# Projection order of the first half, and when the later sample blocks' inputs enter the shared x1 slots, in a fused encoder kernel

A Trainium2 kernel in Tile, reviewed for correctness before it was run.

## The reference

~~~python
import jax, jax.numpy as jnp
from jax import lax
import numpy as np
D_MODEL = 1024
BATCH = 1
SEQ = 256
DEPTH = 1
DEC_BATCH = 1
DEC_SEQ = 2048
PAST_LEN = 128
D_MIX = D_MODEL
HEAD_DIM = 64
N_Q_HEADS = (D_MIX // 2) // HEAD_DIM
N_KV_HEADS = 2
Q_PER_KV = N_Q_HEADS // N_KV_HEADS
D_ATTN = N_Q_HEADS * HEAD_DIM
D_KV = N_KV_HEADS * HEAD_DIM
D_LRU = D_MIX - D_ATTN
N_LRU_BLOCKS = 8
LRU_BLOCK = D_LRU // N_LRU_BLOCKS
LRU_C = 8.0
CONV_W = 4
CONV_PAD = (2, 1)
D_IN = D_ATTN + 2 * D_KV + 2 * D_LRU
D_FF = 4 * D_MODEL
GRID_W = 64
ROPE_HALF = HEAD_DIM // 2
ROPE_THETA = 10000.0
Q_BLOCK = 128
EPS = 1e-6
kernel_name = "hymba_rglru_axial_gqa_encoder"
def rms_norm(x, g):
    xf = x.astype(jnp.float32)
    var = jnp.mean(xf * xf, axis=-1, keepdims=True)
    return (xf * lax.rsqrt(var + EPS) * g.astype(jnp.float32)).astype(x.dtype)
def axial_rope_tables(seq_len):
    rows = seq_len // GRID_W
    row_ids = jnp.repeat(jnp.arange(rows), GRID_W).astype(jnp.float32)
    col_ids = jnp.tile(jnp.arange(GRID_W), rows).astype(jnp.float32)
    inv_freq = ROPE_THETA ** (-jnp.arange(0, ROPE_HALF, 2, dtype=jnp.float32) / ROPE_HALF)
    ang_r = row_ids[:, None, None] * inv_freq
    ang_c = col_ids[:, None, None] * inv_freq
    return (jnp.cos(ang_r), jnp.sin(ang_r), jnp.cos(ang_c), jnp.sin(ang_c))
def _rotate_half(x, cos, sin):
    x1, x2 = jnp.split(x, 2, axis=-1)
    return jnp.concatenate([x1 * cos - x2 * sin, x2 * cos + x1 * sin], axis=-1)
def apply_axial_rope(x, tables):
    cos_r, sin_r, cos_c, sin_c = tables
    xf = x.astype(jnp.float32)
    x_row, x_col = jnp.split(xf, 2, axis=-1)
    out = jnp.concatenate([_rotate_half(x_row, cos_r, sin_r), _rotate_half(x_col, cos_c, sin_c)], axis=-1)
    return out.astype(x.dtype)
def bidir_gqa(q, k, v):
    B, S = q.shape[0], q.shape[1]
    n_blk = S // Q_BLOCK
    qb = (q * (HEAD_DIM ** -0.5)).reshape(B, n_blk, Q_BLOCK, N_KV_HEADS, Q_PER_KV, HEAD_DIM)
    qb = qb.transpose(1, 0, 2, 3, 4, 5)
    def one_block(q_blk):
        s = jnp.einsum('bqkgd,bskd->bkgqs', q_blk, k, preferred_element_type=jnp.float32)
        p = jax.nn.softmax(s, axis=-1).astype(v.dtype)
        return jnp.einsum('bkgqs,bskd->bqkgd', p, v)
    o = lax.map(one_block, qb)
    return o.transpose(1, 0, 2, 3, 4, 5).reshape(B, S, D_ATTN)
def centred_depthwise_conv(x, w, b):
    y = lax.conv_general_dilated(
        x, w.astype(x.dtype)[:, None, :], window_strides=(1,), padding=[CONV_PAD],
        dimension_numbers=('NWC', 'WIO', 'NWC'), feature_group_count=x.shape[-1])
    return y + b.astype(x.dtype)
def _linear_combine(left, right):
    a1, b1 = left
    a2, b2 = right
    return a1 * a2, a2 * b1 + b2
def rglru_scan(x, wa, ba, wx, bx, lam, reverse):
    B, S = x.shape[0], x.shape[1]
    xg = x.reshape(B, S, N_LRU_BLOCKS, LRU_BLOCK)
    r = jax.nn.sigmoid((jnp.einsum('bsnc,ncd->bsnd', xg, wa).reshape(B, S, D_LRU) + ba).astype(jnp.float32))
    i = jax.nn.sigmoid((jnp.einsum('bsnc,ncd->bsnd', xg, wx).reshape(B, S, D_LRU) + bx).astype(jnp.float32))
    log_a = -LRU_C * jax.nn.softplus(-lam.astype(jnp.float32)) * r
    a = jnp.exp(log_a)
    u = jnp.sqrt(-jnp.expm1(2.0 * log_a)) * (i * x.astype(jnp.float32))
    _, h = lax.associative_scan(_linear_combine, (a, u), axis=1, reverse=reverse)
    return h
def recurrent_group(x_br, y_br, conv_w, conv_b, lru_wa, lru_ba, lru_wx, lru_bx, lru_lambda):
    xc = centred_depthwise_conv(x_br, conv_w, conv_b)
    h_fwd = rglru_scan(xc, lru_wa[0], lru_ba[0], lru_wx[0], lru_bx[0], lru_lambda[0], False)
    h_bwd = rglru_scan(xc, lru_wa[1], lru_ba[1], lru_wx[1], lru_bx[1], lru_lambda[1], True)
    return ((h_fwd + h_bwd) * jax.nn.gelu(y_br.astype(jnp.float32))).astype(x_br.dtype)
def encoder_layer(x, norm_mix_g, w_in, q_norm_g, k_norm_g, conv_w, conv_b, lru_wa, lru_ba,
                  lru_wx, lru_bx, lru_lambda, w_out, norm_mlp_g, w_up, w_down):
    B, S = x.shape[0], x.shape[1]
    h = rms_norm(x, norm_mix_g)
    proj = h @ w_in
    splits = [D_ATTN, D_ATTN + D_KV, D_ATTN + 2 * D_KV, D_ATTN + 2 * D_KV + D_LRU]
    q, k, v, x_br, y_br = jnp.split(proj, splits, axis=-1)
    q = rms_norm(q.reshape(B, S, N_Q_HEADS, HEAD_DIM), q_norm_g)
    k = rms_norm(k.reshape(B, S, N_KV_HEADS, HEAD_DIM), k_norm_g)
    v = v.reshape(B, S, N_KV_HEADS, HEAD_DIM)
    tables = axial_rope_tables(S)
    attn = bidir_gqa(apply_axial_rope(q, tables), apply_axial_rope(k, tables), v)
    rec = recurrent_group(x_br, y_br, conv_w, conv_b, lru_wa, lru_ba, lru_wx, lru_bx, lru_lambda)
    x = x + jnp.concatenate([attn, rec], axis=-1) @ w_out
    h = rms_norm(x, norm_mlp_g)
    x = x + jnp.square(jax.nn.relu(h @ w_up)) @ w_down
    return x
def encoder_trunk(x, norm_mix_g, w_in, q_norm_g, k_norm_g, conv_w, conv_b, lru_wa, lru_ba,
                  lru_wx, lru_bx, lru_lambda, w_out, norm_mlp_g, w_up, w_down, norm_final_g):
    for l in range(DEPTH):
        x = encoder_layer(x, norm_mix_g[l], w_in[l], q_norm_g[l], k_norm_g[l], conv_w[l], conv_b[l],
                          lru_wa[l], lru_ba[l], lru_wx[l], lru_bx[l], lru_lambda[l], w_out[l],
                          norm_mlp_g[l], w_up[l], w_down[l])
    return rms_norm(x, norm_final_g)
def setup_inputs(seed: int = 0) -> dict:
    key = jax.random.key(seed)
    ks = jax.random.split(key, 20)
    f32 = jnp.float32
    def nrm(k, shape, scale):
        return jax.random.normal(k, shape, f32) * scale
    a0 = jax.random.uniform(ks[12], (DEPTH, 2, D_LRU), f32, minval=0.9, maxval=0.999)
    return {
        "x_prompt": nrm(ks[0], (BATCH, SEQ, D_MODEL), 1.0),
        "x_sample": nrm(ks[1], (DEC_BATCH, DEC_SEQ, D_MODEL), 1.0),
        "norm_mix_g": 1.0 + nrm(ks[2], (DEPTH, D_MODEL), 0.02),
        "w_in": nrm(ks[3], (DEPTH, D_MODEL, D_IN), D_MODEL ** -0.5),
        "q_norm_g": 1.0 + nrm(ks[4], (DEPTH, HEAD_DIM), 0.02),
        "k_norm_g": 1.0 + nrm(ks[5], (DEPTH, HEAD_DIM), 0.02),
        "conv_w": nrm(ks[6], (DEPTH, CONV_W, D_LRU), CONV_W ** -0.5),
        "conv_b": nrm(ks[7], (DEPTH, D_LRU), 0.01),
        "lru_wa": nrm(ks[8], (DEPTH, 2, N_LRU_BLOCKS, LRU_BLOCK, LRU_BLOCK), LRU_BLOCK ** -0.5),
        "lru_ba": nrm(ks[9], (DEPTH, 2, D_LRU), 0.01),
        "lru_wx": nrm(ks[10], (DEPTH, 2, N_LRU_BLOCKS, LRU_BLOCK, LRU_BLOCK), LRU_BLOCK ** -0.5),
        "lru_bx": nrm(ks[11], (DEPTH, 2, D_LRU), 0.01),
        "lru_lambda": jnp.log(a0) - jnp.log1p(-a0),
        "w_out": nrm(ks[13], (DEPTH, D_MIX, D_MODEL), D_MIX ** -0.5),
        "norm_mlp_g": 1.0 + nrm(ks[14], (DEPTH, D_MODEL), 0.02),
        "w_up": nrm(ks[15], (DEPTH, D_MODEL, D_FF), D_MODEL ** -0.5),
        "w_down": nrm(ks[16], (DEPTH, D_FF, D_MODEL), D_FF ** -0.5),
        "norm_final_g": 1.0 + nrm(ks[17], (D_MODEL,), 0.02),
    }
def reference(x_prompt, x_sample, norm_mix_g, w_in, q_norm_g, k_norm_g, conv_w, conv_b, lru_wa,
              lru_ba, lru_wx, lru_bx, lru_lambda, w_out, norm_mlp_g, w_up, w_down, norm_final_g):
    y_prompt = encoder_trunk(x_prompt, norm_mix_g, w_in, q_norm_g, k_norm_g, conv_w, conv_b, lru_wa,
                             lru_ba, lru_wx, lru_bx, lru_lambda, w_out, norm_mlp_g, w_up, w_down,
                             norm_final_g)
    y_sample = encoder_trunk(x_sample, norm_mix_g, w_in, q_norm_g, k_norm_g, conv_w, conv_b, lru_wa,
                             lru_ba, lru_wx, lru_bx, lru_lambda, w_out, norm_mlp_g, w_up, w_down,
                             norm_final_g)
    return (y_prompt, y_sample)
_drawn_inputs = setup_inputs
def setup_inputs(seed=0):
    import zlib
    import numpy as np
    out = dict(_drawn_inputs(seed))
    spreads = {}
    factors = {'norm_mix_g': 4.647,
     'q_norm_g': 8.0,
     'k_norm_g': 8.0,
     'lru_ba': 36.691,
     'lru_bx': 33.948,
     'norm_mlp_g': 10.885,
     'norm_final_g': 8.213,
     'conv_b': 6.241}
    for name, (base, spread) in spreads.items():
        noise = np.random.default_rng([zlib.crc32(name.encode()), seed]).standard_normal(out[name].shape)
        drawn = base * np.exp(spread * noise) if base else spread * noise
        out[name] = __import__('jax').numpy.asarray(drawn.astype(out[name].dtype))
    for name, factor in factors.items():
        out[name] = (out[name] * factor).astype(out[name].dtype)
    return out
~~~

## The kernel before

This version deadlocked:

~~~text
DeadlockException: Deadlock detected!
Tile x_2799 (needed by I-2807, InstDMACopy from kernel.py::233) is waiting for a slot of tag 'xa' of pool 'x1' (bufs=8); all of that tag's slots are held by hp_348, hp_349, hp_350, hp_351, hp_352, hp_353, hp_354, hp_355.
Tile wgh_1562 (needed by I-1563, InstActivation from kernel.py::353) is waiting for a slot of tag 'wgh' (without tag= or offset=, a tile's tag is its name) of pool 'c1' (bufs=2); all of that tag's slots are held by wgh_1227, wgh_893.
Tile xc_1848 (needed by I-1854, InstActivation from kernel.py::438) is waiting for a slot of tag 'xc' (without tag= or offset=, a tile's tag is its name) of pool 'lru' (bufs=1); all of that tag's slots are held by xc_1550.
Tile qh_1699 (needed by I-1700, InstActivation from kernel.py::412) is waiting for a slot of tag 'xh' of pool 'sl1' (bufs=2); all of that tag's slots are held by xh_1572, xh_1592.
Tile xb_3468 (needed by I-3469, InstTensorCopy from kernel.py::659) is waiting for a slot of tag 'xb' (without tag= or offset=, a tile's tag is its name) of pool 'lru' (bufs=2); all of that tag's slots are held by xb_1759, xb_2900.
Tile x_2504 (needed by I-2512, InstDMACopy from kernel.py::233) is waiting for a slot of tag 'xb' of pool 'x1' (bufs=8); all of that tag's slots are held by k_p_2067, q_p_1271, q_p_648, x_2503, xb_p_1101, xb_p_1436, xb_p_1831, xb_p_767.
[cut]
~~~

Parts that the change does not touch are left out, as marked.

~~~python
import itertools
import math
from contextlib import ExitStack
import numpy as np
import concourse.bass as bass
import concourse.tile as tile
from concourse import mybir
from concourse._compat import with_exitstack
from concourse.masks import make_identity
F32 = mybir.dt.float32
FR = mybir.dt.float32r
AF = mybir.ActivationFunctionType
ALU = mybir.AluOpType
AX = mybir.AxisListType
PSUM = bass.MemoryType.PSUM
P = 128
D = 1024
KC = D // P
SEQ = 256
DEC = 2048
T = SEQ + DEC
NT = 512
EPS = 1e-6
NFF = 32
G = 4
NG = NFF // G
RAW_AT = 11
EVERY = 5
LRU_EVERY = 1
EVAC = 300
ORDER_S = [0, 6, 1, 7, 2, 8, 3, 9, 4, 5, 10, 11, 12, 13]
ORDER_T = [6, 4, 5, 7, 0, 1, 8, 2, 3, 9, 10, 11, 12, 13]
AHEAD = [4, 3, 3]
WBUFS = [3, 3, 3]
POOL_SUB = 3
PA_AT = 2
PA_END = 12
SWAP16 = [(i + 16) % 32 for i in range(32)]
V_GMIX, V_GMLP, V_GFIN = 0, 8, 16
V_QG, V_QGS, V_KG, V_KGS = 24, 25, 26, 27
V_CW, V_CB = 28, 44
V_BA, V_BX, V_LAM = 48, 56, 64
NV = 72
def f32(ap):
    return ap.bitcast(F32)
class Ticks:
    def __init__(self):
        self.active = []
    def spawn(self, g):
        self.active.append(g)
        return g
    def tick(self):
        for g in list(self.active):
            if next(g, self) is self:
                self.active.remove(g)
    def drain(self):
        while self.active:
            self.tick()
@with_exitstack
def trunk(ctx, tc, xT, w_in, w_out, w_up, w_down, vecs, wa, wx, cos, sin, outT):
    nc = tc.nc
    mm = nc.tensor.matmul
    act = nc.scalar.activation
    tt = nc.vector.tensor_tensor
    stt = nc.vector.scalar_tensor_tensor
    ts = nc.vector.tensor_scalar
    gtt = nc.gpsimd.tensor_tensor
# ... lines 68 to 70 left out
    def loadr(out, src):
        load(f32(out), src)
    ticks = Ticks()
    tick, spawn = ticks.tick, ticks.spawn
    const = ctx.enter_context(tc.tile_pool(name="const", bufs=1))
    dram = ctx.enter_context(tc.tile_pool(name="dram", bufs=1, space=bass.MemoryType.DRAM))
    def dtile(shape, name):
        return dram.tile(shape, F32, name=name, tag=name)
    def ctile(shape, name, dt=F32):
        return const.tile(shape, dt, name=name, tag=name)
# ... lines 81 to 90 left out
    segs = [("p", 0, SEQ)] + [(f"s{i}", SEQ + NT * i, NT) for i in range(4)]
    k_d = {r: dtile([2, P, n], f"k_d{r}") for r, n in (("p", SEQ), ("s", DEC))}
    v_d = {r: dtile([P, n // P, 2, P], f"v_d{r}") for r, n in (("p", SEQ), ("s", DEC))}
    q_d = {r: dtile([4, 2, P, n], f"q_d{r}") for r, _, n in segs}
    a_d = {r: dtile([4, 2, P, n], f"a_d{r}") for r, _, n in segs}
    r_d = {r: dtile([4, 2, P, n], f"r_d{r}") for r, n in (("p", SEQ), ("s", DEC))}
# ... lines 97 to 99 left out
    class WStream:
# ... lines 101 to 107 left out
        def _tile(self, tag, dt, i):
            return self.pool.tile([P, 512], dt, tag=tag, name=f"{tag}_{i}", bufs=self.bufs[tag])
        def load(self, end):
            while self.at[0] < end:
                i = self.at[0]
                hi, _, first = self.saved[i]
                if first or hi is None:
                    self.f[i] = self._tile("wf", F32, i)
                    load(self.f[i], self.srcs[i])
                self.at[0] += 1
        def advance(self, now):
            self.load(min(now + self.ahead[0], len(self.srcs)))
            for st, a in list(enumerate(self.ahead))[1:]:
                while self.at[st] < min(now + a, len(self.srcs)):
                    i = self.at[st]
                    if i in self.kept:
# ... lines 124 to 161 left out
    def rsqrt_newton(ps, r, w, mul):
# ... lines 163 to 165 left out
        stt(out=r, in0=w, scalar=3.0, in1=r, op0=ALU.subtract, op1=ALU.mult)
    order_s, order_t = ORDER_S, ORDER_T
    keys = [("i", m, e) for m in order_s + order_t for e in range(2)]
    n1 = len(keys)
# ... lines 170 to 174 left out
    for key in keys:
# ... lines 176 to 184 left out
        if first:
            scratch[key] = [dtile([P, 512], f"w{t}_d{len(scratch)}") if t == "l" or key[0] == "i" else None
                            for t in ("h", "l")]
        saved.append((*scratch[key], first))
    nb = (len(srcs) - n1) // len(segs)
    wp = ctx.enter_context(tc.tile_pool(name="w", bufs=1))
    ws = WStream(wp, srcs, saved, AHEAD, WBUFS, lambda i: nc.vector.tensor_copy if i < 6 else nc.scalar.copy,
                 lambda i: gtt if n1 <= i < n1 + nb and i % POOL_SUB else tt)
    ps_m = ctx.enter_context(tc.tile_pool(name="psm", bufs=1, space=PSUM))
    banks = [itertools.cycle(("m0", "m1", "m2"))]
    def mm_tile(name):
        return ps_m.tile([P, NT], F32, tag=next(banks[0]), name=name)
# ... lines 197 to 205 left out
    def load_keys(r, k1, k2, o, n):
        for k, i in ((k1[0:64], 0), (k1[64:128], 1), (k2[0:64], 0)):
            loadr(k[:, :, o:o + n], k_d[r][i, :, o:o + n].rearrange("(a p) n -> p a n", a=2))
    def load_cat(r, t0, n, up):
        cat = []
        for i in range(4):
            c4 = up.tile([P, G, n], FR, tag=f"u{i % 2}", name=f"cat{i}")
# ... lines 213 to 216 left out
    with ExitStack() as c1:
        hp = c1.enter_context(tc.tile_pool(name="h1", bufs=2))
        cp = c1.enter_context(tc.tile_pool(name="c1", bufs=1))
        xs_ = right.enter_context(ExitStack())
        xp = xs_.enter_context(tc.tile_pool(name="x1", bufs=KC, side="right"))
        sb = c1.enter_context(tc.tile_pool(name="s1", bufs=1))
        sl = c1.enter_context(tc.tile_pool(name="sl1", bufs=2))
        lr = c1.enter_context(tc.tile_pool(name="lru", bufs=1))
        ps_a = c1.enter_context(tc.tile_pool(name="psa1", bufs=1, space=PSUM))
        ps_g = c1.enter_context(tc.tile_pool(name="psg1", bufs=3, space=PSUM))
        ones_h = cp.tile([P, P], F32, name="ones_h")
        nc.vector.memset(ones_h, 0.0)
        nc.vector.memset(ones_h[0:64, 0:64], 1.0 / 64)
        nc.vector.memset(ones_h[64:128, 64:128], 1.0 / 64)
        def load_x(t0, n, xs):
            for k in range(KC):
                load(xs[k], xT[k * P:(k + 1) * P, t0:t0 + n])
            return xs
        def x_tiles(tag):
            return [xp.tile([P, NT], F32, tag=tag, name="x") for _ in range(KC)]
        def split(xs, hh, hl):
            for k in range(KC):
                act(hh[k], xs[k], AF.Identity, scale=vcol(V_GMIX + k))
                stt(out=hl[k], in0=xs[k], scalar=vcol(V_GMIX + k), in1=f32(hh[k]), op0=ALU.mult, op1=ALU.subtract)
                if k % 2:
                    yield
        def squares(xs, n):
            acc = sb.tile([P, NT], F32, tag="acc", name="acc")
            for k in range(KC):
                if k == 0:
                    act(acc[:, :n], xs[k], AF.Square)
                else:
                    s = sb.tile([P, NT], F32, tag="b", name="sq", bufs=3)
                    act(s[:, :n], xs[k], AF.Square)
                    gtt(acc[:, :n], acc[:, :n], s[:, :n], op=ALU.add)
                if k % 2:
                    yield
            return acc
        def roots(acc, n, r):
            ps = ps_a.tile([P, 2, NT], F32, tag="st", name="ps_n")
            mm(ps[:, 0, :n], ones_d, acc[:, :n], start=True, stop=True)
            yield
            w = sb.tile([P, NT], F32, tag="b", name="w1", bufs=3)
# ... lines 260 to 262 left out
        def r_tile():
            return sb.tile([P, NT], F32, tag="r1", name="r1", bufs=2)
        def h_tiles():
            hs = [hp.tile([P, KC, NT], FR, tag=t, name=t) for t in ("hh", "hl")]
            return [[h[:, k, :] for k in range(KC)] for h in hs]
        LW = 1026
        sets = []
        h_p = [[], []]
        for i in range(2):
            for _ in range(KC // 2):
                t = xp.tile([P, NT], FR, tag="xa", name="hp")
                h_p[i] += [t[:, :SEQ], t[:, SEQ:]]
        h_s, r_s = [], []
        r_p = sb.tile([P, SEQ], F32, tag="rp", name="rp")
        xs_p = []
        for _ in range(2):
            t = sb.tile([P, 1024], F32, tag="a", name="x_p", bufs=2)
# ... lines 280 to 285 left out
        for tag in ("xc", "af", "ab", "vf"):
            t = lr.tile([P, LW], F32, tag=tag, name="x1")
            xs1 += [t[:, :NT], t[:, NT:2 * NT]]
        load_x(SEQ + NT, NT, xs1)
        def start():
            yield from split(xs_p, *h_p)
            ws.advance(0)
            acc = yield from squares(xs_p, SEQ)
            h = h_tiles()
            yield from split(xs0, *h)
            h_s.append(h)
            yield from roots(acc, SEQ, r_p)
            h = h_tiles()
            yield from split(xs1, *h)
            h_s.append(h)
            for xs in (xs0, xs1):
                acc = yield from squares(xs, NT)
                r_s.append(r_tile())
                yield from roots(acc, NT, r_s[-1])
        for _ in start():
            pass
        CUT = 1022
# ... lines 308 to 331 left out
        ts(hba, vec[:, V_BA:V_BA + 16], 0.5, None, op0=ALU.mult)
        qkg = ctile([P, 4], "qkg")
        ts(qkg[:, 0:2], vec[:, V_QG:V_QG + 2], -0.0625, None, op0=ALU.mult)
        ts(qkg[:, 2:4], vec[:, V_KG:V_KG + 2], -0.5, None, op0=ALU.mult)
        ts(gfin, vec[:, V_GFIN:V_GFIN + 8], -0.5, None, op0=ALU.mult)
        g_d = [[dtile([P, 512], f"g{t}_d{c}") for t in "hl"] for c in range(4)]
        gate_split = set()
        def load_gates(c):
            if c in gate_split:
                parts = [cp.tile([P, 2, 2, P], FR, tag=t, name=t, bufs=2) for t in ("wgh", "wgl")]
# ... lines 342 to 345 left out
            wgf = sl.tile([P, 512], F32, tag="gz", name="wgf", bufs=2).rearrange("p (g d n) -> p g d n", g=2, d=2)
# ... lines 347 to 351 left out
            wgh = cp.tile([P, 2, 2, P], FR, tag="wgh", name="wgh", bufs=2)
            act(wgh, wgf, AF.Copy)
            wgl = cp.tile([P, 2, 2, P], FR, tag="wgl", name="wgl", bufs=2)
# ... lines 355 to 358 left out
        def project(i, h, n):
            ps = mm_tile("ps_in")
            for k in range(KC):
                mm3(ps[:, :n], *ws[2 * i + k // 4, k % 4], h[0][k], h[1][k], k == 0, k == KC - 1)
                if k == 3:
                    tick()
            tick()
            return ps
        def do_gelu(dst, n, ps, r):
            y = sl.tile([P, NT], F32, tag="gy", name="gy", bufs=2)
            z = sl.tile([P, NT], F32, tag="gz", name="gz", bufs=2)
# ... lines 370 to 378 left out
        def do_qk(qs, g, m, pos, outs):
            ps = ps_a.tile([P, 2, NT], F32, tag="st", name="ps_q")
            w = qs[0].shape[1]
            pf = ps.rearrange("p a n -> p (a n)")[:, :w * len(qs)]
            for i, qq in enumerate(qs):
                s = sb.tile([P, NT], F32, tag="b", name="qs", bufs=3)
# ... lines 385 to 387 left out
            r = sb.tile([P, 1024], F32, tag="r", name="rq")
            act(r[:, :w * len(qs)], pf, AF.Abs_reciprocal_sqrt, bias=eps)
            for i, qq in enumerate(qs):
                sw = sb.tile([P, NT], F32, tag="b", name="qsw", bufs=3)
                nc.vector.stream_shuffle(sw[:, :w], qq, SWAP16)
                p0, pw = pos + (w * i if m > SEQ else 0), min(m, w)
                ct = sb.tile([P, NT], F32, tag="ct", name="ct")
                sn = sb.tile([P, NT], F32, tag="sn", name="sn")
# ... lines 396 to 402 left out
                t = sb.tile([P, NT], F32, tag="b", name="wq", bufs=3)
# ... lines 404 to 409 left out
                for o, ww, dh, dl in outs[i]:
                    qh = sl.tile([P, NT], FR, tag="xh", name="qh", bufs=2)
                    act(qh[:, :ww], qq[:, o:o + ww], AF.Copy)
                    ql = sl.tile([P, NT], FR, tag="xl", name="ql", bufs=2)
# ... lines 414 to 417 left out
        def do_v(r, t0, n, ps, root):
            v = sl.tile([P, NT], F32, tag="gy", name="v", bufs=2)
            evac(v[:, :n], ps[:, :n], root)
            yield
            pt = ps_g.tile([P, NT], F32, tag="g", name="pt")
# ... lines 423 to 426 left out
            for o in range(0, n // P, 2):
                vt = sl.tile([P, NT], FR, tag="xh", name="vt", bufs=2)
# ... lines 429 to 436 left out
        def lru_gates(gates, xb, xc, gt, o, m, c):
# ... lines 438 to 441 left out
            xh = sl.tile([P, NT], FR, tag="xh", name="xh", bufs=2)
            act(xh[:, :m], xc[:, o:o + m], AF.Copy)
            xl = sl.tile([P, NT], FR, tag="xl", name="xl", bufs=2)
            gtt(xl[:, :m], xc[:, o:o + m], f32(xh[:, :m]), op=ALU.subtract)
            yield
            for d in range(2):
                for g in range(2):
                    ps = ps_g.tile([P, NT], F32, tag="g", name="ps_g")
# ... lines 450 to 453 left out
        gate_w = {}
        convs = {}
        def lru(pieces, groups, w, done, gen):
            xc, af, ab, vf, vb = [lr.tile([P, LW], F32, tag=t, name=t) for t in ("xc", "af", "ab", "vf", "vb")]
            s2 = lr.tile([P, 2, LW], F32, tag="s2", name="s2")
            sf, sb_ = s2[:, 0, :], s2[:, 1, :]
            left = {}
            for (xb, o, m, c) in pieces:
                if c not in gate_w:
                    while any(g in ticks.active for g in left.get(c - 2, ())):
                        yield
                    gate_w[c] = load_gates(c)
                g = lru_gates(gate_w[c], xb, xc, [[af, ab], [vf, vb]], o, m, c)
                next(g)
                convs[gen] -= 1
                left.setdefault(c, []).append(spawn(g))
                yield
            while any(g in ticks.active for l in left.values() for g in l):
                yield
            for (a, s, v, d) in ((af, sf, vf, 0), (ab, sb_, vb, 1)):
# ... lines 474 to 488 left out
        def lru_prompt(xb):
            done = []
            yield from lru([(xb[c], SEQ * c, SEQ, c) for c in range(4)],
                           [(SEQ * c, SEQ, c, None) for c in range(4)], 4 * SEQ, done, 0)
            while len(gelus["p"]) < 4 or any(g in ticks.active for g in gelus["p"]):
                yield
            for c in range(4):
                ge = sb.tile([P, NT], F32, tag="b", name="ge", bufs=3)
# ... lines 497 to 499 left out
        def lru_sample(c, xb, hf, gen):
# ... lines 501 to 504 left out
            done = []
            yield from lru([(xb[:, o - t0:], o - t0, m, c) for o, m in mine],
                           [(0, n, c, cfw[:, c:c + 1] if hf else None)], n, done, gen)
            if hf == 0:
# ... lines 509 to 511 left out
        def lru_out(pool, dst, ge, ab, ub, hf, init):
# ... lines 513 to 516 left out
            rh = pool.tile([P, NT], FR, tag="xh", name="rh", bufs=2)
            act(rh[:, :w], hf, AF.Copy)
            rl = pool.tile([P, NT], FR, tag="xl", name="rl", bufs=2)
# ... lines 520 to 522 left out
        def attention_p(heads):
            def xa(name, dt=FR):
                return xp.tile([P, NT], dt, tag="xa", name=name)
            k1, k2, vv = [xp.tile([P, NT], FR, tag="xb", name=t) for t in ("k1p", "k2p", "vvp")]
# ... lines 527 to 532 left out
            for j in heads:
                o_sb = xp.tile([P, NT], F32, tag="xb", name="osbp")
                accs = []
                for kv in range(2):
# ... lines 537 to 539 left out
                    for t, i in ((qd[0:64], 0), (qd[64:128], 0), (ql[0:64], 1)):
                        loadr(t.rearrange("p (j n) -> p j n", j=2), q_d["p"][j:j + 2, i, rows, :].rearrange("j p n -> p j n"))
                    yield
                    mx = sb.tile([P, 4], F32, tag="mxp", name="mxp", bufs=2)
                    for i in range(0, 4, 2):
                        s = ps_m.tile([P, NT], F32, tag="m2", name="s_mxp")
# ... lines 546 to 550 left out
                    pm = ps_m.tile([P, NT], F32, tag="m2", name="pmp")
# ... lines 552 to 556 left out
                    for c in range(2):
                        ks = slice(c * P, (c + 1) * P)
                        s = ps_m.tile([P, NT], F32, tag="m2", name="s_tp")
# ... lines 560 to 571 left out
                    po = ps_m.tile([P, NT], F32, tag="m2", name="pop")
                    for i, (c, t) in enumerate(parts):
                        mm(po, vv[:, c, kv, :], t, start=i == 0, stop=i == 3)
                    sh = xa("shp", F32)
                    act(sh[rows, :], po[other, :], AF.Copy)
                    tt(o_sb[rows, :], po[rows, :], sh[rows, :], op=ALU.add)
                    ah, al = [xp.tile([P, NT], FR, tag="xb", name=t) for t in ("ahp", "alp")]
                    act(ah, pfs[1], AF.Copy)
                    tt(al, pfs[1], f32(ah), op=ALU.subtract)
                    accs += [(half[kv], ah), (half[kv], al)]
                    yield
                pden = ps_m.tile([P, NT], F32, tag="m2", name="pdenp")
                for i, (hv, t) in enumerate(accs):
                    mm(pden, hv, t, start=i == 0, stop=i == 3)
                rc = xa("rcp", F32)
                nc.vector.reciprocal(rc, pden)
                gtt(o_sb, o_sb, rc, op=ALU.mult)
                yield
                oh, ol = xa("ohp"), xa("olp")
                act(oh, o_sb, AF.Copy)
                tt(ol, o_sb, f32(oh), op=ALU.subtract)
                for i, t in enumerate((oh, ol)):
                    store(a_d["p"][j:j + 2, i].rearrange("j p n -> p j n"), f32(t).rearrange("p (j n) -> p j n", j=2))
        XW = 1036
        gelus = {"p": [], "s": []}
        tail = ctile([P, 4, 4], "tail")
        cfw = ctile([P, 4], "cfw")
        queue = []
        closed = []
        def lru_worker():
            while queue or not closed:
                if queue:
                    yield from queue.pop(0)
                yield
        spawn(lru_worker())
        def enter(xs, t):
            acc = yield from squares(xs, NT)
            while not sets:
                yield
            sets.pop(0)
            h = h_tiles()
            r = r_tile()
            yield from split(xs, *h)
            h_s.append(h)
            yield from roots(acc, NT, r)
            r_s.append(r)
        entering = []
        def enter_all():
            while len(h_s) < 4:
                while not entering:
                    yield
                xs, t = entering.pop(0)
                yield from enter(xs, t)
        spawn(enter_all())
        xb_p, q_p = [], []
        pa = None
        for hf in range(2):
            tiles = [("s", 2 * hf, NT * 2 * hf), ("s", 2 * hf + 1, NT * (2 * hf + 1))]
            if hf == 0:
                tiles = [("p", None, 0)] + tiles
            for ii, m in enumerate((order_s, order_t)[hf]):
                i = hf * len(order_s) + ii
                end = ii == len(order_s) - 1
                ws.advance(2 * i)
                if hf == 0 and ii == RAW_AT:
                    entering.append((load_x(SEQ + 2 * NT, NT, x_tiles("xb")), 2))
                if hf == 1 and ii == PA_AT:
                    banks[0] = itertools.cycle(("m0", "m1"))
                    pa = spawn(attention_p([0, 2]))
                if hf == 1 and ii == PA_END:
                    while pa in ticks.active:
                        tick()
                    banks[0] = itertools.cycle(("m0", "m1", "m2"))
                    xs_.close()
                    u_p2 = right.enter_context(tc.tile_pool(name="up2", bufs=2, side="right"))
                    h_p2 = right.enter_context(tc.tile_pool(name="hp2", bufs=1, side="right"))
                    cat = load_cat("p", 0, SEQ, u_p2)
                if 6 <= m < 10:
                    c = m - 6
                    gen = 1 + c + 4 * hf
                    while convs.get(gen - 2):
                        tick()
                    xb = lr.tile([P, XW], F32, tag="xb", name="xb", bufs=2)
                    if hf == 0:
                        nc.vector.memset(xb[:, 0:2], 0.0)
                        off = 2
                    else:
                        nc.vector.tensor_copy(xb[:, 0:4], tail[:, c, :])
                        nc.vector.memset(xb[:, 1028:1029], 0.0)
                        off = 4
                if m <= 4:
                    qs = sb.tile([P, 1024], F32, tag="a", name="qk", bufs=2)
                for r, t, t0 in tiles:
                    if t is None:
                        ps = project(i, h_p, SEQ)
                        root = r_p
                        if 6 <= m < 10:
                            x = xp.tile([P, NT], F32, tag="xb", name="xb_p")
                            xb_p.append(x)
                            nc.vector.memset(x[:, 0:2], 0.0)
                            nc.vector.memset(x[:, SEQ + 2:SEQ + 3], 0.0)
                            evac(x[:, 2:2 + SEQ], ps[:, :SEQ], root)
                            if len(xb_p) == 4:
                                convs[0] = 4
                                queue.append(lru_prompt(xb_p))
                        elif m >= 10:
                            gelus["p"].append(spawn(do_gelu(gel_d["p"][m - 10], SEQ, ps, root)))
                        elif m == 5:
                            spawn(do_v("p", 0, SEQ, ps, root))
                        elif m == 4:
                            k = xp.tile([P, NT], F32, tag="xb", name="k_p")[:, :SEQ]
                            evac(k, ps[:, :SEQ], root)
                            spawn(do_qk([k], qkg[:, 2:4], SEQ, 0, [[(0, SEQ, k_d["p"][0], k_d["p"][1])]]))
                        else:
                            if m % 2 == 0:
                                q_p.append(xp.tile([P, NT], F32, tag="xb", name="q_p"))
                            o = SEQ * (m % 2)
                            evac(q_p[-1][:, o:o + SEQ], ps[:, :SEQ], root)
                            if m == 3:
                                spawn(do_qk(q_p, qkg[:, 0:2], SEQ, 0,
                                            [[(SEQ * e, SEQ, q_d["p"][2 * j + e, 0], q_d["p"][2 * j + e, 1])
                                              for e in range(2)] for j in range(2)]))
                        if end:
                            entering.append((load_x(SEQ + 3 * NT, NT, x_tiles("xa")), 3))
                        continue
                    while len(h_s) <= t:
                        tick()
                    ps = project(i, h_s[t], NT)
                    if end:
                        sets.append(t)
                    while len(r_s) <= t:
                        tick()
                    root = r_s[t]
                    o = NT * (t % 2)
                    if 6 <= m < 10:
                        evac(xb[:, off + o:off + o + NT], ps, root)
                    elif m >= 10:
                        spawn(do_gelu(gel_d["s"][m - 10, :, t0:t0 + NT], NT, ps, root))
                    elif m == 5:
                        spawn(do_v("s", t0, NT, ps, root))
                    else:
                        evac(qs[:, o:o + NT], ps, root)
                if 6 <= m < 10:
                    if hf == 0:
                        nc.vector.tensor_copy(tail[:, c, :], xb[:, 2 + 1020:2 + 1024])
                    convs[gen] = 3 if hf else 2
                    queue.append(lru_sample(c, xb, hf, gen))
                elif m <= 4:
                    outs = []
                    for _, t, t0 in tiles[-2:]:
                        if m == 4:
                            outs.append([(0, NT, k_d["s"][0, :, t0:t0 + NT], k_d["s"][1, :, t0:t0 + NT])])
                        else:
                            outs.append([(0, NT, q_d[f"s{t}"][m, 0], q_d[f"s{t}"][m, 1])])
                    g = qkg[:, 2:4] if m == 4 else qkg[:, 0:2]
                    spawn(do_qk([qs[:, :NT], qs[:, NT:]], g, 1024, 1024 * hf, outs))
        closed.append(True)
        ticks.drain()
    with ExitStack() as c2:
        banks[0] = itertools.cycle(("m0", "m1"))
        sm = c2.enter_context(tc.tile_pool(name="m2", bufs=1))
        kvp = c2.enter_context(tc.tile_pool(name="kv", bufs=1))
        qp = c2.enter_context(tc.tile_pool(name="q2", bufs=2))
        pp = c2.enter_context(tc.tile_pool(name="p2", bufs=3))
        sb = c2.enter_context(tc.tile_pool(name="s2", bufs=2))
        ps_s = c2.enter_context(tc.tile_pool(name="pss", bufs=2, space=PSUM))
        ps_x = c2.enter_context(tc.tile_pool(name="psx", bufs=1, space=PSUM))
        kv_s = [kvp.tile([P, 2, DEC], FR, tag="k1", name="k1"), kvp.tile([65, 2, DEC], FR, tag="k2", name="k2"),
                kvp.tile([P, DEC // P, 320], FR, tag="vv", name="vv2")]
# ... lines 741 to 751 left out
        for r, _, _ in segs[1:]:
            for j in range(4):
                for kv in range(2):
                    rows = slice(64 * kv, 64 * kv + 64)
                    units.append((kv_s, DEC, kv, [q_d[r][j, i, rows, :] for i in range(2)],
                                  [a_d[r][j, i] for i in range(2)], 1))
        def qview(ap, nj):
            return ap.rearrange("p (j n) -> p j n", j=nj) if nj > 1 else ap
        def load_q(u):
            _, _, _, q, _, nj = units[u]
            qd = qp.tile([P, NT], FR, tag="qd", name="qd", bufs=3)
# ... lines 763 to 765 left out
        def load_ql(u):
            _, _, _, q, _, nj = units[u]
            ql = qp.tile([65, NT], FR, tag="ql", name="ql2")
# ... lines 769 to 771 left out
        def guard(u):
# ... lines 773 to 780 left out
            mx = sb.tile([P, 4, 4], F32, tag="mx", name="mx", bufs=2)
            for b in range(nb):
                for i in range(4):
                    s = ps_x.tile([P, NT], F32, tag="aux", name="s_mx", bufs=2)
# ... lines 785 to 788 left out
            if nb > 1:
                m4 = sb.tile([P, 4], F32, tag="m4", name="m4", bufs=2)
                nc.vector.tensor_reduce(m4, mx[:, :, :nb], axis=AX.X, op=ALU.max)
            yield
            pm = ps_x.tile([P, NT], F32, tag="aux", name="pm", bufs=2)
# ... lines 794 to 796 left out
        def finish(u, accs, o_sb, sd):
            _, _, _, _, out, nj = units[u]
            pden = ps_x.tile([P, NT], F32, tag="aux", name="pden", bufs=2)
            for i, (hv, a) in enumerate(accs):
                mm(pden, hv, a, start=i == 0, stop=i == 3)
            rc = sb.tile([P, NT], F32, tag="sh", name="rc", bufs=1)
# ... lines 803 to 809 left out
            oh = sb.tile([P, NT], FR, tag="dh", name="oh", bufs=2)
            act(oh, o_sb, AF.Copy)
            ol = sb.tile([P, NT], FR, tag="dl", name="ol", bufs=2)
# ... lines 813 to 819 left out
        def combine(u, po, pq, acc):
# ... lines 821 to 823 left out
            if kv == 0:
                pair[:] = [sb.tile([P, NT], F32, tag="osb", name="osb", bufs=1),
                           sb.tile([P, NT], F32, tag="sd", name="sd", bufs=1), []]
            o_sb, sd, accs = pair
            sh = sb.tile([P, NT], F32, tag="sh", name="sh", bufs=1)
# ... lines 829 to 833 left out
            ah = sb.tile([P, NT], FR, tag="dh", name="dh", bufs=2)
            act(ah, acc, AF.Copy)
            al = sb.tile([P, NT], FR, tag="dl", name="dl", bufs=2)
# ... lines 837 to 839 left out
            if kv == 1:
                yield from finish(u, accs, o_sb, sd)
        LAG = 3
        def attention():
            tail = []
            qt[0] = load_q(0)
            yield from guard(0)
            yield
            for u, (kvt, nk, kv, _, _, _) in enumerate(units):
# ... lines 849 to 852 left out
                acc = sb.tile([P, NT], F32, tag="acc2", name="acc2", bufs=2)
                po = ps_x.tile([P, NT], F32, tag="o", name="po")
                pq = ps_m.tile([P, NT], F32, tag="m2", name="pq")
                tail.append(values(u, po, pq, acc, vv, kv, nkc, qd, ql, k1, k2))
                i = 0
                while i < nkc or g is not None:
                    i += 1
                    if g is not None and next(g, tail) is tail:
# ... lines 861 to 864 left out
                    yield
            while tail:
                for v in list(tail):
                    if next(v, tail) is tail:
                        tail.remove(v)
                yield
        def values(u, po, pq, acc, vv, kv, nkc, qd, ql, k1, k2):
            p = {}
            whole, part = 192 * kv, 64 + 64 * kv
            for c in range(nkc + LAG):
                if c < nkc:
                    ks = slice(c * P, (c + 1) * P)
                    s = ps_s.tile([P, NT], F32, tag="s", name="s_t")
# ... lines 878 to 884 left out
                if c < nkc:
                    act(s, s, AF.Exp)
                    ph = pp.tile([P, NT], FR, tag="ph", name="ph", bufs=LAG + 1)
                    act(ph, s, AF.Copy)
                    pl = pp.tile([P, NT], FR, tag="pl", name="pl", bufs=LAG)
# ... lines 890 to 895 left out
                yield
            yield from combine(u, po, pq, acc)
        def mean_sq(acc, n):
            ps = ps_x.tile([P, NT], F32, tag="aux", name="ps_st", bufs=2)
            mm(ps[:, :n], ones_d, acc[:, :n], start=True, stop=True)
            return ps
        def sum_sq(acc, m, src, n):
            if m == 0:
                act(acc[:, :n], src, AF.Square)
            else:
                s = sm.tile([P, NT], F32, tag="ev", name="sq", bufs=2)
# ... lines 907 to 909 left out
        def out_evac(r, m, t0, n, ps, hh, hl, acc):
            x = sm.tile([P, NT], F32, tag="xr", name="xr", bufs=2)
# ... lines 912 to 927 left out
        def up_evac(ps, n, uh, ul, f):
            e = sm.tile([P, NT], F32, tag="ev", name="rl2", bufs=2)
# ... lines 930 to 934 left out
        def final(r, t0, n, ys, r2):
            acc = sm.tile([P, NT], F32, tag="accf", name="accf", bufs=1)
            for m in range(KC):
                y = ys[m]
                x = sm.tile([P, NT], F32, tag="xr", name="x2r", bufs=2)
# ... lines 940 to 947 left out
            rr = sm.tile([P, NT], F32, tag="accf", name="r3", bufs=1)
            w = sm.tile([P, NT], F32, tag="ev", name="w3", bufs=2)
# ... lines 950 to 957 left out
        def last_prepare(r, n, y, m, r2):
            x = sm.tile([P, NT], F32, tag="xr", name="x2r", bufs=2)
# ... lines 960 to 963 left out
        def last_add(y, s, m, ps, r2, sq):
            z = sm.tile([P, NT], F32, tag="ev", name="zl", bufs=2)[:, s]
# ... lines 966 to 977 left out
        def last_end(t0, s, ys, sums):
            yield
            ps = ps_x.tile([P, NT], F32, tag="aux", name="ps_f", bufs=2)[:, s]
# ... lines 981 to 983 left out
            rr = sm.tile([P, NT], F32, tag="xr", name="rl", bufs=2)[:, s]
            w = sm.tile([P, NT], F32, tag="xr", name="wl", bufs=2)[:, s]
# ... lines 986 to 992 left out
        def mlp(r, t0, n, hp, up, yp, cat, last=False):
            hh = hp.tile([P, KC, n], FR, tag="hh", name="h2h")
            hl = hp.tile([P, KC, n], FR, tag="hl", name="h2l")
            acc = sm.tile([P, NT], F32, tag="r2", name="accm", bufs=1)
            for m in range(0, KC, 2):
                pss = [mm_tile("ps_o") for _ in range(2)]
                for b in range(2):
                    for e in range(2):
                        i = next(at)
                        ws.advance(i)
                        for k in range(4):
                            mm3(pss[e][:, :n], *ws[i, k], cat[2 * b][:, k, :n], cat[2 * b + 1][:, k, :n],
                                b == 0 and k == 0, b == 1 and k == 3)
                        tick()
                        if b == 1:
                            spawn(out_evac(r, m + e, t0, n, pss[e], hh, hl, acc))
            ys = [yp.tile([P, n], F32, tag="y", name=f"y{m}") for m in range(KC)]
            us = {}
            for kind, g, f in up_down():
                if kind == "u":
                    if f == 0:
                        us[g] = (up.tile([P, G, n], FR, tag="u0", name="uh"), up.tile([P, G, n], FR, tag="u1", name="ul"))
                    ps = mm_tile("ps_u")
                    for b in range(2):
                        i = next(at)
                        ws.advance(i)
                        for k in range(4):
                            mm3(ps[:, :n], *ws[i, k], hh[:, 4 * b + k, :n], hl[:, 4 * b + k, :n],
                                b + k == 0, b == 1 and k == 3)
                        tick()
                    spawn(up_evac(ps, n, *us[g], f))
                elif not (last and g == NG - 1):
                    uh, ul = us[g]
                    for e in range(2):
# ... lines 1027 to 1029 left out
                        for k in range(G):
                            mm3(ps[:, :n], *ws[i, k], uh[:, k, :n], ul[:, k, :n], k == 0, k == G - 1)
                        tick()
                        y = ys[2 * f + e]
                        if g == 0:
                            act(y[:, :n], ps[:, :n], AF.Copy)
                        else:
                            tt(y[:, :n], y[:, :n], ps[:, :n], op=ALU.add)
                            if last and g == NG - 2:
                                spawn(last_prepare(r, n, y, 2 * f + e, acc))
            if last:
                uh, ul = us[NG - 1]
                for o in range(0, n, n // 2):
                    s = slice(o, o + n // 2)
                    sq = sm.tile([P, NT], F32, tag="accf", name="sql", bufs=1)
                    sums = []
                    for m in range(KC):
# ... lines 1047 to 1049 left out
                        for k in range(G):
                            mm3(ps, *ws[i, k], uh[:, k, s], ul[:, k, s], k == 0, k == G - 1)
                        tick()
                        sums.append(last_add(ys[m], s, m, ps, acc, sq))
                    spawn(last_end(t0, s, ys, [sq[:, s]] + sums[-2:]))
            else:
                finals.append(spawn(final(r, t0, n, ys, acc)))
        def lru_back(ob):
            for c in range(4):
                init = 0.0
                for t0, m in reversed(cuts):
                    s = slice(t0, t0 + m)
                    ts_ = [ob.tile([P, NT], F32, tag=t, name=t, bufs=2)[:, :m] for t in ("ab", "ub", "hf", "ge")]
# ... lines 1063 to 1069 left out
        for m in range(KC):
            ws.kept[len(srcs) - KC + m] = [t.rearrange("p a n -> p (a n)")[:, NT * m:NT * m + NT] for t in kv_s[::2]]
        spawn(load_kv())
        spawn(faster(attention(), EVERY))
        with ExitStack() as c3:
            back = spawn(lru_back(c3.enter_context(tc.tile_pool(name="back", bufs=2))))
            mlp(*segs[0], h_p2, u_p2, c3.enter_context(tc.tile_pool(name="yp2", bufs=8)), cat)
            while back in ticks.active or any(g in ticks.active for g in finals):
                tick()
        right.close()
        hp = c2.enter_context(tc.tile_pool(name="h2", bufs=1))
        yp = c2.enter_context(tc.tile_pool(name="y2", bufs=8))
        up = c2.enter_context(tc.tile_pool(name="u2", bufs=2))
        for b, (r, t0, n) in list(enumerate(segs))[1:]:
            while 8 * b - 1 not in finished:
                tick()
            mlp(r, t0, n, hp, up, yp, load_cat(r, t0 - SEQ, n, up), b == len(segs) - 1)
        ticks.drain()
def up_down():
    seq = []
# ... lines 1090 to 1113 left out
def _layout(i):
# ... lines 1115 to 1126 left out
    qg = np.tile(a["q_norm_g"][0], 2)
    kg = np.tile(a["k_norm_g"][0], 2)
# ... lines 1129 to 1139 left out
_INS = ["xT", "w_in", "w_out", "w_up", "w_down", "vecs", "wa", "wx", "cos", "sin"]
def kernel(**inputs):
    import concourse.bacc as _bacc
    from concourse.bass_utils import run_bass_kernel_spmd as _run
    nc = _bacc.Bacc("TRN2", target_bir_lowering=False, num_devices=1)
    lay = _layout(inputs)
    arrays, args = {}, []
    for name in _INS:
        arrays[f"in_{name}_dram"] = lay[name]
        args.append(nc.dram_tensor(f"in_{name}_dram", lay[name].shape, mybir.dt.from_np(lay[name].dtype),
                                   kind="ExternalInput").ap())
    args.append(nc.dram_tensor("out_0_dram", (D, T), F32, kind="ExternalOutput").ap())
# ... lines 1152 to 1157 left out
~~~

## The change

The change sets out to remove the build deadlock around the `x1` pool, whose `xb` slots pass from the prompt's q, k and LRU inputs to the third sample block. The gelu projections are interleaved with the LRU and q projections, so the prompt's LRU no longer waits on gelus that come much later. The load into `xb` moves to the last projection, behind a loop that ticks until the prompt's convolutions and its q/k work have been issued. `enter` now takes its h tiles and splits first, so its `acc`, `b` and `r1` tiles come after that older work.

~~~diff
--- before.py
+++ after.py
@@ -23,13 +23,13 @@
 EPS = 1e-6
 NFF = 32
 G = 4
 NG = NFF // G
-RAW_AT = 11
+RAW_AT = 13
 EVERY = 5
 LRU_EVERY = 1
 EVAC = 300
-ORDER_S = [0, 6, 1, 7, 2, 8, 3, 9, 4, 5, 10, 11, 12, 13]
+ORDER_S = [0, 6, 1, 10, 7, 2, 11, 8, 3, 12, 9, 13, 4, 5]
 ORDER_T = [6, 4, 5, 7, 0, 1, 8, 2, 3, 9, 10, 11, 12, 13]
 AHEAD = [4, 3, 3]
 WBUFS = [3, 3, 3]
 POOL_SUB = 3
@@ -604,16 +604,16 @@
                     yield from queue.pop(0)
                 yield
         spawn(lru_worker())
         def enter(xs, t):
-            acc = yield from squares(xs, NT)
             while not sets:
                 yield
             sets.pop(0)
             h = h_tiles()
-            r = r_tile()
             yield from split(xs, *h)
             h_s.append(h)
+            acc = yield from squares(xs, NT)
+            r = r_tile()
             yield from roots(acc, NT, r)
             r_s.append(r)
         entering = []
         def enter_all():
@@ -622,9 +622,9 @@
                     yield
                 xs, t = entering.pop(0)
                 yield from enter(xs, t)
         spawn(enter_all())
-        xb_p, q_p = [], []
+        xb_p, q_p, qk_p = [], [], []
         pa = None
         for hf in range(2):
             tiles = [("s", 2 * hf, NT * 2 * hf), ("s", 2 * hf + 1, NT * (2 * hf + 1))]
             if hf == 0:
@@ -633,8 +633,10 @@
                 i = hf * len(order_s) + ii
                 end = ii == len(order_s) - 1
                 ws.advance(2 * i)
                 if hf == 0 and ii == RAW_AT:
+                    while convs.get(0, 1) or any(g in ticks.active for g in qk_p):
+                        tick()
                     entering.append((load_x(SEQ + 2 * NT, NT, x_tiles("xb")), 2))
                 if hf == 1 and ii == PA_AT:
                     banks[0] = itertools.cycle(("m0", "m1"))
                     pa = spawn(attention_p([0, 2]))
@@ -680,18 +682,18 @@
                             spawn(do_v("p", 0, SEQ, ps, root))
                         elif m == 4:
                             k = xp.tile([P, NT], F32, tag="xb", name="k_p")[:, :SEQ]
                             evac(k, ps[:, :SEQ], root)
-                            spawn(do_qk([k], qkg[:, 2:4], SEQ, 0, [[(0, SEQ, k_d["p"][0], k_d["p"][1])]]))
+                            qk_p.append(spawn(do_qk([k], qkg[:, 2:4], SEQ, 0, [[(0, SEQ, k_d["p"][0], k_d["p"][1])]])))
                         else:
                             if m % 2 == 0:
                                 q_p.append(xp.tile([P, NT], F32, tag="xb", name="q_p"))
                             o = SEQ * (m % 2)
                             evac(q_p[-1][:, o:o + SEQ], ps[:, :SEQ], root)
                             if m == 3:
-                                spawn(do_qk(q_p, qkg[:, 0:2], SEQ, 0,
-                                            [[(SEQ * e, SEQ, q_d["p"][2 * j + e, 0], q_d["p"][2 * j + e, 1])
-                                              for e in range(2)] for j in range(2)]))
+                                qk_p.append(spawn(do_qk(q_p, qkg[:, 0:2], SEQ, 0,
+                                                        [[(SEQ * e, SEQ, *[q_d["p"][2 * j + e, z] for z in range(2)])
+                                                          for e in range(2)] for j in range(2)])))
                         if end:
                             entering.append((load_x(SEQ + 3 * NT, NT, x_tiles("xa")), 3))
                         continue
                     while len(h_s) <= t:
~~~

## The check

The check is the build for the chip, then a run in the instruction-level simulator with its race detector on. The run must end, and the outputs must be finite and agree with the reference within bounds. The ways it can end:

A. it passes
B. a data race: two accesses to the same memory (SBUF, PSUM or DRAM) that nothing orders, a PSUM bank conflict among them
C. a semaphore race: a wait that different increments can meet, or an increment or clear that is not ordered with a wait and can change what the wait sees
D. deadlock or hang: instructions wait on each other for ever, whether the build finds the cycle, the simulator stops, or the run times out
E. NaN or inf turns up in an output or on the way
F. wrong values: finite, but they differ from the reference by more than the check allows
G. a read of memory that was never written or still holds another tile's data, or an access out of bounds
H. the build refuses the kernel: no space, an operand or instruction that the hardware rules do not allow, or a check of the builder such as low-precision accumulation
I. the chip stops the program with an error

## The review, before the run

**x1, tag `xb` (8 slots).** The prompt writes four `xb_p`, two `q_p` and one `k_p`, seven tiles. `x_tiles("xb")` then needs all eight slots. The new loop `while convs.get(0, 1) or any(g in ticks.active for g in qk_p): tick()` runs at `ii == 13`, after m=9 (ii 10), m=3 (ii 8) and m=4 (ii 12). All readers of the seven tiles are therefore issued before the load. The loop ends: `convs[0]` is set to 4 at m=9, and the worker reaches the prompt after three sample items. Safe in itself.

**x1, tag `xa`.** The eight `hp` tiles are last read by the prompt projection at ii 13. `x_tiles("xa")` follows that projection. Safe.

**`enter`.** `h_tiles()` comes after `sets.pop(0)`, and `sets.append(t)` follows the last projection with that set. `r_tile()` now comes after four split yields and four squares yields. By then `do_v`, spawned at ii 13, has evacuated with the old `r1`. The main loop waits on `len(h_s)` and `len(r_s)` separately, so appending h early is harmless. By the end of the first projection of half two both entries are done, before `attention_p` takes `xa` and `xb`.

**Sample `xb` (2 slots).** `while convs.get(gen - 2): tick()` covers the reuse. Safe.

**Gelus.** m=10..13 now sit at ii 3, 6, 9 and 11. The prompt's wait on `gelus["p"]` can end before the last projection. Values and weight keys follow the order lists, so numerics do not change.

**Gate weights, `wgh`/`wgl` (2 slots): least trusted.** `gate_w` outlives each `lru` call, and a load happens only under `if c not in gate_w`. No visible line removes an entry. The queue order is fixed: sample 0, 1 and 2 are queued at m=6, 7 and 8. At m=9 the prompt is queued before sample 3. The new `ORDER_S` keeps 6, 7, 8, 9 in that order, so this queue is unchanged.

The old report shows whether the prompt reuses the cached gates.
- In sample 2, `xc_1550` is followed by six LRU tiles (1550 to 1555), then the gate load, with `wgh_1562`.
- In the prompt, `xc_1848` takes 1848 to 1853, and the next id is I-1854, the convolution activation at line 438.
- There is no room for a gate load, so c=0 was already in `gate_w`. The prompt reads `wgh_893`, and by the same rule `wgh_1227` for c=1.

This agrees with the report holding both tiles. `xh_1572` and `xh_1592` own both `xh` slots, so the gate matmuls of samples 0 and 1 had finished. Only later readers can keep `wgh_893` and `wgh_1227` alive.

The cycle is then:
1. Sample 2's third `wgh` needs the slot of gate 0 or gate 1.
2. Both are held until the prompt's gate matmuls have read them.
3. Those matmuls need the prompt's `xc`, which has one slot, held by sample 2.
4. Sample 2 cannot release `xc` before its gates, which need the third `wgh`.

`left.get(c - 2)` does not help: `left` is local to one `lru` call and knows nothing of the later prompt reader. No changed line touches `gate_w`, the two slots, `xc` or the queue order. The `x1`, `qh` and sample `xb` waits in the report can all follow from this stall through `xh`, `xc` and the PSUM banks.

The remaining doubt is the elided code, which might drop gate entries. The report's ids show that it did not do so before the prompt.

**Races, rules, space.** Pools, shapes and operand forms are unchanged, and Tile orders the accesses. The DRAM scratch is read after its writers in program order.

Chances: A 6%, B 0.5%, C 0.5%, D 90%, E 0.5%, F 1%, G 0.5%, H 1%, I 0%.

Forecast: D

## The result

The version deadlocked.

~~~text
DeadlockException: Deadlock detected!
Tile xc_2217 (needed by I-2223, InstActivation from kernel.py::438) is waiting for a slot of tag 'xc' (without tag= or offset=, a tile's tag is its name) of pool 'lru' (bufs=1); all of that tag's slots are held by xc_1780.
Tile wgh_1792 (needed by I-1793, InstActivation from kernel.py::353) is waiting for a slot of tag 'wgh' (without tag= or offset=, a tile's tag is its name) of pool 'c1' (bufs=2); all of that tag's slots are held by wgh_1342, wgh_893.
Tile xb_3468 (needed by I-3469, InstTensorCopy from kernel.py::661) is waiting for a slot of tag 'xb' (without tag= or offset=, a tile's tag is its name) of pool 'lru' (bufs=2); all of that tag's slots are held by xb_2165, xb_2972.
Tile qh_1929 (needed by I-1930, InstActivation from kernel.py::412) is waiting for a slot of tag 'xh' of pool 'sl1' (bufs=2); all of that tag's slots are held by xh_1802, xh_1822.
Tile ct_2786 (needed by I-2788, InstDMACopy from kernel.py::396) is waiting for a slot of tag 'ct' (without tag= or offset=, a tile's tag is its name) of pool 's1' (bufs=1); all of that tag's slots are held by ct_2642.
Tile sn_2787 (needed by I-2789, InstDMACopy from kernel.py::397) is waiting for a slot of tag 'sn' (without tag= or offset=, a tile's tag is its name) of pool 's1' (bufs=1); all of that tag's slots are held by sn_2643.
Tile gz_2435 (needed by I-2437, InstActivation from kernel.py::371) is waiting for a slot of tag 'gz' (without tag= or offset=, a tile's tag is its name) of pool 'sl1' (bufs=2); all of that tag's slots are held by wgf_1786, wgf_2391.
Tile gy_2548 (needed by I-2550, InstTensorTensor from kernel.py::155) is waiting for a slot of tag 'gy' (without tag= or offset=, a tile's tag is its name) of pool 'sl1' (bufs=2); all of that tag's slots are held by gy_2434, gy_2475.
Tile wh_27_2698 (needed by I-2699, InstTensorCopy from kernel.py::131) is waiting for a slot of tag 'wh' of pool 'w' (bufs=3); all of that tag's slots are held by wh_24_2347, wh_25_2516, wh_26_2519.
Tile wf_58_5031 (needed by I-5032, InstDMACopy from kernel.py::116) is waiting for a slot of tag 'wf' of pool 'w' (bufs=3); all of that tag's slots are held by wf_27_2514, wf_56_4897, wf_57_4899.
Tile x_2709 (needed by I-2717, InstDMACopy from kernel.py::233) is waiting for a slot of tag 'xb' of pool 'x1' (bufs=8); all of that tag's slots are held by k_p_2582, q_p_1386, q_p_648, x_2708, xb_p_1240,
  line 1154, in kernel: with tile.TileContext(nc, schedule_with_timeline_sim=True) as tc:
~~~

## The repair

A later version passed the same check. Against the failing version:

~~~diff
--- before.py
+++ after.py
@@ -482,18 +482,19 @@
                 stt(out=s[:, :w], in0=a[:, :w], scalar=1.0, in1=s[:, :w], op0=ALU.add, op1=ALU.mult)
                 gtt(s[:, :w], s[:, :w], v[:, :w], op=ALU.mult)
             yield
             for (o, m, c, carry) in groups:
                 scan(sf[:, o:o + m], af[:, o:o + m], sf[:, o:o + m], 0.0 if carry is None else carry,
                      op0=ALU.mult, op1=ALU.add)
             done += [ab, sb_, sf]
         def lru_prompt(xb):
             done = []
+            gate_w.clear()
             yield from lru([(xb[c], SEQ * c, SEQ, c) for c in range(4)],
                            [(SEQ * c, SEQ, c, None) for c in range(4)], 4 * SEQ, done, 0)
             while len(gelus["p"]) < 4 or any(g in ticks.active for g in gelus["p"]):
                 yield
             for c in range(4):
                 ge = sb.tile([P, NT], F32, tag="b", name="ge", bufs=3)
                 load(ge[:, :SEQ], gel_d["p"][c])
                 lru_out(sl, r_d["p"][c], ge[:, :SEQ], *[t[:, SEQ * c:SEQ * c + SEQ] for t in done], 0.0)
                 yield
~~~

## Why

**The fault.** Three places combine, and the change edits none of them:
- `gate_w = {}` outlives every `lru` call.
- `if c not in gate_w` loads gates only when the entry is absent.
- `wgh` has two slots (`bufs=2`) and `xc` has one.

A cached gate tile therefore stays alive until its last reader, even if that reader belongs to a much later `lru` call.

**Code order.** `lru_worker` runs one item at a time. `ORDER_S` keeps 6, 7, 8, 9 in sequence, and at m=9 the prompt is appended before sample 3. The order is sample 0, 1, 2, prompt, sample 3.

Samples 0, 1 and 2 each load a new gate: `wgh_893` (c=0), `wgh_1342` (c=1) and `wgh_1792` (c=2). Sample 2's call begins with `xc_1780`. Its six LRU tiles are 1780 to 1785, then come `wgf_1786` and `wgh_1792`.

The next call is the prompt. Its tiles are 2217 to 2222, and the next id is I-2223, the activation at line 438. No gate tile was made, so c=0 came from `gate_w` and the prompt reads `wgh_893`. `wgh_1342` is still held as well, which the prompt's c=1 read explains.

**The cycle.**
1. `wgh_1792` (sample 2) waits for a slot. The holders `wgh_893` and `wgh_1342` are earlier tiles, but the prompt's gate matmuls, later in code, still have to read them.
2. Those matmuls need `xc_2217`, the prompt's tile, which waits for the one `xc` slot.
3. `xc_1780` holds that slot. It is sample 2's earlier tile. Both of sample 2's `xh` copies already have slots and the report still shows `xc_1780` held, so a later reader, in lines left out, keeps it until after sample 2's gates, which need `wgh_1792`.

`left.get(c - 2)` does not prevent this, because `left` is local to one call.

**The other lines of the report.** `qh_1929` waits behind `xh_1802` and `xh_1822`. These are sample 2's two pieces (`convs[gen]` is 2 in the first half), whose gates are stuck. The `x1` wait on `x_2709` follows: the `xb_p` tiles are read by the prompt's stalled work, and the q/k tiles by `do_qk`, whose `qh` tiles queue for the same `xh` slots. The `gz` wait shows `wgf_1786` as a holder directly. The `ct`, `sn`, `gy`, `wh`, `wf` and LRU `xb` lines fit as backlog; their chains are not traced.

**Not a new fault.** The report before the change has the same shape: `wgh_1562` behind `wgh_1227` and `wgh_893`, and `xc_1848` behind `xc_1550`. `ORDER_S`, `RAW_AT`, the reordered `enter` and the `qk_p` loop neither cause nor remove it.

**The repair.** It is one line, `gate_w.clear()` at the start of `lru_prompt`. The body runs when the worker reaches the prompt, after sample 2's gates have been issued. The prompt then takes fresh `wgh`/`wgl` tiles, for the known gates presumably through the `if c in gate_split` branch (the line that fills that set is left out). The last readers of `wgh_893` and `wgh_1342` become samples 0 and 1, so sample 2 gets its slot. Within the prompt, `left.get(c - 2)` now covers the reuse of the two slots. This cures the cycle by shortening lifetimes, at the cost of extra loads.

**Not settled.** If the second half also reused the prompt's gates for c=0 and c=1, the prompt's own loads for c=2 and c=3 would meet the same trap. The passing run implies that a line left out drops or replaces those entries; which one is not shown. Whether the version before the change would pass with `gate_w.clear()` alone is not shown by any run here; its `x1` wait may have been a second cycle.

## On a chip

The build refuses the kernel with `DeadlockException`, so no program reaches a chip. If the same slot waits were emitted, sample 2 and the prompt would wait on each other for ever; the Trainium skill's "Debugging Trainium Hangs" names an unsatisfiable set of dependencies or semaphore waits as one cause of kernel hangs. No chip run is shown.

## The review in hindsight

The review forecast the right letter and the right cycle. The deciding step was counting ids in the earlier report: "There is no room for a gate load, so c=0 was already in `gate_w`." That turned a guess about a cache into a fact about who reads `wgh_893`. The new report repeats the pattern with 2217 to 2222 followed by I-2223.

The second good step was checking that the queue order depends only on the relative order of 6, 7, 8 and 9, which the new `ORDER_S` preserves. With no changed line touching `gate_w`, `wgh` or `xc`, that showed the edits could not remove the cycle, however carefully they handled `x1`.

It treated the `x1`, `qh` and sample `xb` waits as things that "can all follow from this stall", which the new report fits. It also stated its remaining doubt, that lines left out might drop gate entries, and limited it with the ids: none had been dropped before the prompt. No real flaw shows in the argument.

## What to carry to other kernels

When a dictionary caches tiles of a tag with few slots, count the readers across all calls that share the dictionary. A cache hit in a later call extends the tile's life past loads that come earlier in code order. When a change answers a deadlock report, find the closed cycle first: tile ids that follow one another show whether a call allocated a tile or reused one. Easing one waiting pool does not help if the cycle runs through others.
